# A change to a kernel

A Trainium2 kernel in raw Bass. Each change is traced through the code before it is run; then its result is given, and at the end why.

## The inputs

From the reference program:

~~~python
D_MODEL = 2048
BATCH = 1
SEQ = 128
DEPTH = 4
DEC_BATCH = 1
DEC_SEQ = 256
PAST_LEN = 128
GRID_W = 64
N_MIXERS = 3
N_A = (DEPTH + 2) // 3
N_B = (DEPTH + 1) // 3
N_C = DEPTH // 3
NORM_EPS = 1e-6
MLA_HEADS = 16
QK_NOPE = 128
QK_ROPE = 64
V_HEAD = 128
KV_LORA = 512
MLA_WIDTH = MLA_HEADS * V_HEAD
MLA_NQ = MLA_HEADS * (QK_NOPE + QK_ROPE)
MLA_IN = MLA_NQ + KV_LORA + QK_ROPE + MLA_WIDTH
ROPE_BASE = 10000.0
Q_BLOCK = 128
S5_WIDTH = D_MODEL
S5_GROUP = 16
S5_GROUPS = S5_WIDTH // S5_GROUP
S5_STATE = 64
DT_MIN = 1e-3
DT_MAX = 1e-1
GLA_HEADS = 4
GLA_DK = D_MODEL // 2 // GLA_HEADS
GLA_DV = D_MODEL // GLA_HEADS
GATE_RANK = 16
GATE_NORM = 16.0
GLA_CHUNK = 64
GLA_NK = GLA_HEADS * GLA_DK
GLA_NV = GLA_HEADS * GLA_DV
GLA_IN = 2 * GLA_NK + 2 * GLA_NV + 2 * GATE_RANK
kernel_name = "hybrid_diffusion_mla_s5_gla_step"
~~~

The reference program's inputs, by name, type and shape:

~~~text
x_prompt: float32 [1, 128, 2048]
x_sample: float32 [1, 256, 2048]
cache_mla_ckv: float32 [1, 2, 128, 512]
cache_mla_krope: float32 [1, 2, 128, 64]
state_s5: float32 [1, 1, 2, 128, 64, 2]
state_gla: float32 [1, 1, 2, 4, 256, 512]
c: float32 [1, 2048]
c_ctx: float32 [2048]
ada_w: float32 [4, 2048, 6144]
ada_b: float32 [4, 6144]
norm_pre: float32 [4, 2048]
norm_post: float32 [4, 2048]
mla_w_in: float32 [2, 2048, 5696]
mla_kv_norm: float32 [2, 512]
mla_w_ukv: float32 [2, 512, 4096]
mla_w_out: float32 [2, 2048, 2048]
s5_w_in: float32 [1, 2048, 4096]
s5_a_re: float32 [1, 2, 128, 64]
s5_a_im: float32 [1, 2, 128, 64]
s5_log_dt: float32 [1, 2, 128]
s5_b_re: float32 [1, 2, 128, 64, 16]
s5_b_im: float32 [1, 2, 128, 64, 16]
s5_c_re: float32 [1, 2, 128, 16, 64]
s5_c_im: float32 [1, 2, 128, 16, 64]
s5_d: float32 [1, 2048]
s5_w_glu: float32 [1, 2048, 2048]
s5_b_glu: float32 [1, 2048]
s5_w_out: float32 [1, 2048, 2048]
gla_w_in: float32 [1, 2048, 6176]
gla_w_g2: float32 [1, 2, 16, 1024]
gla_b_g: float32 [1, 2, 1024]
gla_norm: float32 [1, 512]
gla_w_out: float32 [1, 2048, 2048]
~~~

## The kernel

This version passes the check below. Parts that the changes do not touch are left out, as marked.

~~~python
from contextlib import ExitStack
import numpy as np
import concourse.bass as bass
from concourse import mybir
ALU = mybir.AluOpType
ACT = mybir.ActivationFunctionType
AX = mybir.AxisListType
F32 = mybir.dt.float32
U32 = mybir.dt.uint32
F32R = mybir.dt.float32r
P = 128
D = 2048
KT = D // P
CTX, LAT, PAST = 128, 256, 128
TOK = CTX + LAT
NT = TOK // P
COND = ((0, 0, CTX), (1, CTX, TOK))
TILE_COND = (0, 1, 1)
DEPTH = 4
EPS = 1e-6
GC = 512
HEADS, NOPE, ROPE, VH, LORA = 16, 128, 64, 128, 512
NQ = HEADS * (NOPE + ROPE)
KEYS = CTX + LAT + PAST
SM_SCALE = float(NOPE + ROPE) ** -0.5
ROPE_BASE, GRID_W = 10000.0, 64
SG, SC, SN, ST = 128, 16, 64, 8
SCH = TOK // ST
SCX = CTX // ST
GH, GDK, GDV, GRANK, GCH = 4, 256, 512, 16, 64
GATE_NORM = 16.0
ARENA = 23000
ADA_GROUPS = DEPTH * 12
# ... lines 34 to 57 left out
def layer_jobs(layers):
    jobs = []
    for l in layers:
        jobs += {
            0: [(f"q{l}", 8, 384), (f"ckv{l}", 1, GC), (f"krope{l}", 1, ROPE), (f"gate{l}", 4, GC), (f"ukv{l}", 2, GC),
                (f"out{l}", 4, GC)],
            1: [(f"{name}{l}", 4, GC) for name in ("u", "gate", "glu", "out")],
            2: [(f"q{l}", 2, GC), (f"k{l}", 2, GC), (f"v{l}", 4, GC), (f"r{l}", 4, GC), (f"glr{l}", 1, 2 * GRANK),
                (f"out{l}", 4, GC)],
        }[l % 3]
    return jobs
def first_groups(layers):
    first, n = {}, 0
    for name, groups in [(f"ada{l}{part}", 6) for l in range(DEPTH) for part in "ab"] + \
            [job[:2] for job in layer_jobs(layers)]:
        first[name] = n
        n += groups
    return first
def stage_list(layers):
# ... lines 77 to 81 left out
    for l in range(DEPTH):
        names += [f"ada{l}.{s}" for s in ("rows", "transposed", "ready")]
    kinds = {0: ("projected", "kv_rstd", "kv_normed", "kv_transposed", "kv_copied", "rotated", "roped", "attended", "split"),
             1: ("projected", "gate_parked", "contributions", "scanned", "mixed", "gated", "gated_y", "glu", "split"), 2: ("projected", "z0", "z_taken0", "z1", "z_taken1", "abs", "softplus", "log_gates", "attended", "split")}
    for l in layers:
        names += [f"norm{l}.{s}" for s in ("stats", "scales", "scaled", "turned0", "copied0", "turned1", "copied1", "split")]
        names += [f"mix{l}.{s}" for s in kinds[l % 3]]
        names += [f"out{l}.{s}" for s in ("gate", "gate_spread", "gate_copied", "projected", "stats", "rstd", "scaled",
                                          "added")]
    return names
def build(nc, ins, outs, consts, layers=range(DEPTH), dbg=None):
    ctx = ExitStack()
    with ctx:
        def sb(name, shape, dt=F32):
            return ctx.enter_context(nc.sbuf_tensor(name, shape, dt))
        def sem(name):
            return ctx.enter_context(nc.semaphore(name))
        raw = sb("raw", [P, 4, 4, GC])
        w_hi = sb("w_hi", [P, 2, 4, GC], F32R)
        w_lo = sb("w_lo", [P, 2, 4, GC], F32R)
        ident = sb("ident", [P, P])
        vecs = sb("vecs", [P, 4, P])
# ... lines 104 to 107 left out
        with nc.sbuf_tensor("hT_lo", [P, KT, TOK], F32R) as hT_lo, nc.sbuf_tensor("hT_hi", [P, KT, TOK], F32R) as hT_hi:
# ... lines 109 to 111 left out
        FIRST_GROUP = first_groups(layers)
        def nth(l):
            return sum(1 for m in layers if m < l and m % 3 == l % 3)
# ... lines 115 to 127 left out
        banks = [ctx.enter_context(nc.psum_tensor(f"bank{i}", [P, 512], F32)) for i in range(8)]
# ... lines 129 to 137 left out
        sums_taken = [sem("sums_taken0"), sem("sums_taken1")]
        stage_done = sem("stage_done")
        inputs_in = sem("inputs_in")
        small_in = sem("small_in")
# ... lines 142 to 145 left out
        stage_names = stage_list(layers)
        def after(name):
            return 3 * (stage_names.index(name) + 1)
        class Stages:
            def __init__(self, eng):
                self.eng, self.n = eng, 0
            def at(self, name):
                assert stage_names[self.n] == name, (stage_names[self.n], name)
                self.eng.drain().then_inc(stage_done, 1)
                self.n += 1
                self.eng.wait_ge(stage_done, 3 * self.n)
        def layer_chunk(g0, u, s):
            return 4 * (g0 + u - ADA_GROUPS) + s
        def load_group(sp, i, g0, u, src, cols):
            for s in range(4):
                if g0 < ADA_GROUPS:
                    sp.wait_ge(ada_used, i * 8 + (4 * (g0 + u) + s + 1))
                else:
                    sp.wait_ge(lo_ready, i * 8 + (layer_chunk(g0, u, s) + 1))
                sp.dma_start(raw[:, s, :, 0:cols], src(s, u)).then_inc(landed[s], 16)
        def loop_groups(eng, name, groups, body):
            g0 = FIRST_GROUP[name]
            if groups >= 4:
                with eng.Fori(0, groups // 2) as i:
                    for u in range(2):
                        body(i, g0, u)
            else:
                for g in range(groups):
                    body(0, g0, g)
        def load_job(sp, name, groups, weight, col0, cols=GC):
            wv = weight.rearrange("(s k p) n -> s p k n", k=4, p=P)
            def body(i, g0, u):
                load_group(sp, i, g0, u, lambda s, u: wv[s, :, :, bass.ds(i * (2 * GC) + (col0 + u * GC), cols)], cols)
            loop_groups(nc.sync, name, groups, body)
        def group_sums(pe, i, g0, u, tiles, cols=GC):
            half = (g0 + u) % 2
            pe.wait_ge(sums_taken[half], i * 2 + 2 * ((g0 + u) // 2 + 1))
            for s in range(4):
                pe.wait_ge(lo_ready, i * 8 + (layer_chunk(g0, u, s) + 5))
                for k in range(4):
                    kt = 4 * s + k
                    first, last = kt == 0, kt == KT - 1
                    if tiles is not None:
                        at = 0
                        for m, width in enumerate(tiles):
                            for n, (wp, hp) in enumerate(((w_hi, hT_hi), (w_hi, hT_lo), (w_lo, hT_hi))):
                                mm = nc.tensor.matmul(banks[4 * half + m][0:width, 0:TOK],
                                                      wp[:, s % 2, k, at:at + width], hp[:, kt, :],
                                                      start=(first and n == 0), stop=(last and n == 2))
                            at += width
                    else:
                        for t in range(NT):
                            for n, (hp, wp) in enumerate(((hT_hi, w_hi), (hT_hi, w_lo), (hT_lo, w_hi))):
                                mm = nc.tensor.matmul(banks[4 * half + t][:, 0:cols], hp[:, kt, t * P:(t + 1) * P],
                                                      wp[:, s % 2, k, 0:cols],
                                                      start=(first and n == 0), stop=(last and n == 2))
                mm.then_inc(chunk_used, 1)
            nc.tensor.drain().then_inc(sums_ready, 1)
        def ada_sums(pe, i, g0, u):
            half = (g0 + u) % 2
            pe.wait_ge(sums_taken[half], i * 2 + 2 * ((g0 + u) // 2 + 1))
            for s in range(4):
                pe.wait_ge(landed[s], i * 32 + 16 * (g0 + u + 1))
                for k in range(4):
                    kt = 4 * s + k
                    mm = nc.tensor.matmul(banks[4 * half][0:2, :], silu_c[:, kt, :], raw[:, s, k, :],
                                          start=(kt == 0), stop=(kt == KT - 1))
                mm.then_inc(ada_used, 1)
            nc.tensor.drain().then_inc(sums_ready, 1)
        jobs = layer_jobs(layers)
        def split_chunk(eng, i, g0, u, s, name, cols):
            n = layer_chunk(g0, u, s)
            if name[0] == "q" and cols == 384:
                parts = [(slice(0, 256), 0, NOPE), (slice(256, 384), NOPE, NOPE + ROPE)]
                src = raw[:, s, :, 0:cols].rearrange("p k (h n) -> p k h n", h=2)
                pick = lambda to, out, a, b: (to[:, s % 2, :, out].rearrange("p k (h n) -> p k h n", h=2), src[:, :, :, a:b])
            else:
                parts = [(slice(0, cols), 0, cols)]
                pick = lambda to, out, a, b: (to[:, s % 2, :, out], raw[:, s, :, a:b])
            if eng == "act":
# ... lines 226 to 230 left out
                nc.scalar.drain().then_inc(hi_ready, 1)
            else:
                nc.vector.wait_ge(hi_ready, i * 8 + (n + 1))
                for part in parts:
# ... lines 235 to 237 left out
        def split_next(eng, name):
            at = 0 if name is None else [j[0] for j in jobs].index(name) + 1
            if at < len(jobs):
                job, _, cols = jobs[at]
                split_chunk(eng, 0, FIRST_GROUP[job], 0, 0, job, cols)
        def stream(eng, name, write=None, share=1):
            unit = {"act": nc.scalar, "dve": nc.vector}[eng]
            g0 = FIRST_GROUP[name]
            _, groups, cols = [j for j in jobs if j[0] == name][0]
            def group(i, u, last):
                for s in range(1, 4):
                    split_chunk(eng, i, g0, u, s, name, cols)
                if last:
                    split_next(eng, name)
                else:
                    split_chunk(eng, i, g0, u + 1, 0, name, cols)
                if write:
                    unit.wait_ge(sums_ready, i * 2 + (g0 + u + 1))
                    half = (g0 + u) % 2
                    write(i, u, half)
                    unit.drain().then_inc(sums_taken[half], share)
            if groups > 4:
                with unit.Fori(0, groups // 2 - 1) as i:
                    for u in range(2):
                        group(i, u, False)
                done = groups - 2
            else:
                done = 0
            for g in range(done, groups):
                group(g // 2, g % 2, g == groups - 1)
        h_splits = {"act": 0, "dve": 0}
        def split_h(eng, quarters=range(4)):
            for q in quarters:
                k = slice(4 * q, 4 * q + 4)
                h_splits[eng] += 1
                if eng == "act":
                    nc.scalar.activation(hT_hi[:, k, :], h32[:, k, :], ACT.Copy)
                    nc.scalar.drain().then_inc(h_hi_ready, 1)
                else:
                    nc.vector.wait_ge(h_hi_ready, h_splits[eng])
                    nc.vector.tensor_tensor(hT_lo[:, k, :], h32[:, k, :], hT_hi[:, k, :], ALU.subtract)
        def act_copy(out, in_):
            return nc.scalar.activation(out, in_, ACT.Copy)
        VEC = {"c_ctx": (0, 0), "c": (0, 16), "b_glu": (0, 32), "d": (0, 48), "norm_pre": (0, 64),
# ... lines 282 to 284 left out
        def vec(name, at=0, n=16):
            tile_, col = VEC[name]
            return vecs[:, tile_, col + at:col + at + n]
# ... lines 288 to 322 left out
        INPUT_LOADS = 12
        rows_zero = sem("rows_zero")
        result_out = sem("result_out")
        MLA_LOADS = 7
        def pe_program(pe):
            st = Stages(nc.tensor)
            pe.wait_ge(inputs_in, 16 * INPUT_LOADS)
            pe_start(pe, st)
            pe_s5_basics(pe, st)
            for l in range(DEPTH):
                pe_ada(pe, st, l)
            for l in layers:
                pe_norm(pe, st, l)
                [pe_mla, pe_s5, pe_gla][l % 3](pe, st, l)
                pe_out(pe, st, l)
        def pe_start(pe, st):
            st.at(f"rows_in")
            for a in range(4):
                nc.tensor.transpose(banks[0][:, a * P:(a + 1) * P], rows_v[:, a, :], ident[:, :])
            st.at(f"rows_transposed")
            st.at(f"vectors_ready")
            st.at(f"silu_c")
        def pe_ada(pe, st, l):
            def body(i, g0, u):
                ada_sums(pe, i, g0, u)
            for part in range(2):
                loop_groups(nc.tensor, f"ada{l}{'ab'[part]}", 6, body)
                pe_s5_batch(pe, 2 * l + part)
            st.at(f"ada{l}.rows")
            for j in range(48):
                nc.tensor.transpose(banks[0][:, 2 * j:2 * j + 2], mrow[0:2, j * P:(j + 1) * P], ident[0:2, 0:2])
            st.at(f"ada{l}.transposed")
            st.at(f"ada{l}.ready")
        def pe_norm(pe, st, l):
            st.at(f"norm{l}.stats")
            st.at(f"norm{l}.scales")
            st.at(f"norm{l}.scaled")
            for half in range(2):
                for k in range(8 * half, 8 * half + 8):
                    for t in range(NT):
                        nc.tensor.transpose(banks[k % 8][:, t * P:(t + 1) * P], xn[:, t, k * P:(k + 1) * P],
                                            ident[:, :])
                st.at(f"norm{l}.turned{half}")
                st.at(f"norm{l}.copied{half}")
            st.at(f"norm{l}.split")
        def pe_out(pe, st, l):
# ... lines 369 to 375 left out
            st.at(f"out{l}.gate_copied")
            def body(i, g0, u):
                group_sums(pe, i, g0, u, None)
            loop_groups(nc.tensor, f"out{l}", 4, body)
# ... lines 380 to 385 left out
            def q_body(i, g0, u):
                group_sums(pe, i, g0, u, [P] * 3)
# ... lines 388 to 390 left out
            def gate_body(i, g0, u):
                group_sums(pe, i, g0, u, [P] * 4)
# ... lines 393 to 409 left out
        def seen(t):
            return (0, CTX) if t == 0 else (CTX, KEYS)
# ... lines 412 to 419 left out
        def split_pair(eng, l, pair):
            if pair < 8:
                split_chunk(eng, 0, FIRST_GROUP[f"ukv{l}"], pair // 4, pair % 4, f"ukv{l}", GC)
            else:
                split_next(eng, f"ukv{l}")
        def score_bank(h, t):
            return banks[2 * (h % 2) + (t == 2)][:, 384:512] if t == 0 else banks[2 * (h % 2) + (t == 2)][:, 0:384]
        def copy_piece(eng, l, pair, j):
            unit, copy = {"act": (nc.scalar, act_copy), "dve": (nc.vector, nc.vector.tensor_copy)}[eng]
            if j % 2 != (eng == "dve"):
                return
            unit.wait_ge(kv_ready, 32 * nth(l) + 4 * pair + j + 1)
            if j < 2:
                copy(kT[:, pair % 2, j, :], banks[7][:, :])
            else:
                t = 2 * (j - 2)
                copy(v_sb[:, pair % 2, t:t + 2, :], banks[7][:, :].rearrange("p (a b) -> p a b", a=2))
            unit.drain().then_inc(kv_copied, 1)
        def pe_attention(pe, st, l):
            base = 16 * nth(l)
            def piece(pair, j):
                n = 2 * base + 4 * pair + j
                if j == 0:
                    pe.wait_ge(lo_ready, layer_chunk(FIRST_GROUP[f"ukv{l}"], 0, pair) + 5)
                if n:
                    pe.wait_ge(kv_copied, n)
# ... lines 446 to 462 left out
            def scores(h):
                pe.wait_ge(kv_copied, 2 * base + 4 * (h // 2) + 2)
                if h >= 2:
                    pe.wait_ge(exps_ready, base + h - 1)
                for t in range(3):
                    a, b = seen(t)
                    out = score_bank(h, t)
                    nc.tensor.matmul(out, qn[:, h, t * P:(t + 1) * P], kT[:, (h // 2) % 2, h % 2, a:b],
                                     start=True, stop=False)
                    nc.tensor.matmul(out, qr[:, h // 2, t * P:(t + 1) * P], kr_pad[:, h % 2, a:b],
                                     start=False, stop=True)
                nc.tensor.drain().then_inc(scores_ready, 1)
# ... lines 475 to 518 left out
                    def write(i, u, half):
                        act_copy(mrow[0:2, bass.ds(i * 1024 + (part * 3072 + u * GC), GC)], banks[4 * half][0:2, :])
                    def take(i, g0, u):
                        act.wait_ge(sums_ready, i * 2 + (g0 + u + 1))
                        half = (g0 + u) % 2
                        write(i, u, half)
                        nc.scalar.drain().then_inc(sums_taken[half], 2)
# ... lines 526 to 559 left out
            def write(i, u, half):
                act_copy(o_sb[:, 0, bass.ds(i * 1024 + u * GC, GC)], banks[4 * half][:, :])
                act_copy(o_sb[:, 1, bass.ds(i * 1024 + u * GC, GC)], banks[4 * half + 1][:, :])
# ... lines 563 to 573 left out
            def q_write(i, u, half):
                act_copy(qn[:, bass.ds(i * 4 + 2 * u, 1), :], banks[4 * half][:, 0:TOK])
                act_copy(qn[:, bass.ds(i * 4 + 2 * u + 1, 1), :], banks[4 * half + 1][:, 0:TOK])
            stream("act", f"q{l}", q_write)
            act.wait_ge(x_saved, 16 * parked(l))
            def ckv_write(i, u, half):
                for t in range(NT):
                    act_copy(ckv_sb[:, t, :], banks[4 * half + t][:, :])
            stream("act", f"ckv{l}", ckv_write, share=2)
            stream("act", f"krope{l}")
            def gate_write(i, u, half):
                for m in range(4):
                    nc.scalar.activation(gateT[:, bass.ds(i * 8 + 4 * u + m, 1), :], banks[4 * half + m][:, 0:TOK], ACT.Silu)
# ... lines 587 to 602 left out
            def exps(h):
                act.wait_ge(maxes_ready, base + h + 1)
                for t in range(3):
                    a, b = seen(t)
                    nc.scalar.activation(p_sb[:, h % 2, t, 0:b - a], score_bank(h, t), ACT.Exp, scale=SM_SCALE,
                                         bias=mx[:, t:t + 1], accum_out=sm[:, t:t + 1])
                nc.scalar.drain().then_inc(exps_ready, 1)
# ... lines 610 to 678 left out
            def write(i, u, half):
                nc.vector.tensor_copy(o_sb[:, 2, bass.ds(i * 1024 + u * GC, GC)], banks[4 * half + 2][:, :])
# ... lines 681 to 694 left out
            def q_write(i, u, half):
                nc.vector.tensor_copy(qr[:, bass.ds(i * 2 + u, 1), :], banks[4 * half + 2][:, 0:TOK])
# ... lines 697 to 699 left out
            def krope_write(i, u, half):
                for t in range(NT):
                    for d in range(2):
                        nc.vector.tensor_copy(kr_sb[:, t, d * ROPE:(d + 1) * ROPE], banks[4 * half + t][:, 0:ROPE])
# ... lines 704 to 734 left out
            def maxes(h):
                dve.wait_ge(scores_ready, base + h + 1)
                for t in range(3):
                    nc.vector.reduce_max(mx[:, 4 + t:5 + t], score_bank(h, t), AX.X)
                nc.vector.drain()
                nc.vector.tensor_scalar(mx[:, 0:3], mx[:, 4:7], -SM_SCALE, None, ALU.mult)
                nc.vector.drain().then_inc(maxes_ready, 1)
            def normalize(h):
                dve.wait_ge(exps_ready, base + h + 1)
                nc.vector.reciprocal(sm[:, 4:7], sm[:, 0:3])
                nc.vector.drain()
                for t in range(3):
                    a, b = seen(t)
                    p = p_sb[:, h % 2, t, 0:b - a]
                    nc.vector.tensor_scalar(p, p, sm[:, 4 + t:5 + t], None, ALU.mult)
                nc.vector.drain().then_inc(probs_ready, 1)
            def gate_head(h):
                dve.wait_ge(heads_ready, base + h + 1)
                nc.vector.tensor_tensor(h32[:, h, :], banks[6][:, 0:TOK], gateT[:, h, :], ALU.mult)
                nc.vector.drain().then_inc(heads_done, 1)
# ... lines 755 to 801 left out
        def g_gate(h, d):
            return h32[:, 4 * h + 2 * d:4 * h + 2 * d + 2, :]
# ... lines 804 to 820 left out
        def g_steps(d):
            c = [("c", 0, b) for b in ((0, 1), (1, 0))[d]]
            l_ = [("l", t, b) for t in ((1, 2), (2, 1))[d] for b in ((0, 1), (1, 0))[d]]
            order = [c[0], l_[0], c[1], l_[1], l_[2], l_[3]]
            return [(k, t, b, (k, t, b) in (c[0], l_[0]), (k, t, b) == l_[-1]) for k, t, b in order]
        UPD = 5
        def pe_gla(pe, st, l):
            for name, groups in (("q", 2), ("k", 2)):
                def body(i, g0, u):
                    group_sums(pe, i, g0, u, [P] * 4)
                loop_groups(nc.tensor, f"{name}{l}", groups, body)
            def v_body(i, g0, u):
                group_sums(pe, i, g0, u, None)
            loop_groups(nc.tensor, f"v{l}", 4, v_body)
            def r_body(i, g0, u):
                group_sums(pe, i, g0, u, [P] * 4)
# ... lines 837 to 906 left out
        def act_gla(act, st, l):
            for name, dst in (("q", g_q), ("k", g_k)):
                def write(i, u, half, dst=dst):
                    for m in range(2):
                        act_copy(dst[:, 4 * u + m, :], banks[4 * half + m][:, 0:TOK])
                stream("act", f"{name}{l}", write)
            def v_write(i, u, half):
                for t in range(2):
                    act_copy(g_v[:, t, bass.ds(i * 1024 + u * GC, GC)], banks[4 * half + t][:, :])
            stream("act", f"v{l}", v_write)
            def r_write(i, u, half):
                for m in range(4):
                    nc.scalar.activation(g_r[:, bass.ds(i * 8 + 4 * u + m, 1), :], banks[4 * half + m][:, 0:TOK], ACT.Silu)
# ... lines 920 to 930 left out
            S = 1.0 / GATE_NORM
# ... lines 932 to 964 left out
                def write(i, u, half, dst=dst):
                    for m in range(2, 4):
                        nc.vector.tensor_copy(dst[:, 4 * u + m, :], banks[4 * half + m][:, 0:TOK])
                stream("dve", f"{name}{l}", write)
            def v_write(i, u, half):
                nc.vector.tensor_copy(g_v[:, 2, bass.ds(i * 1024 + u * GC, GC)], banks[4 * half + 2][:, :])
            stream("dve", f"v{l}", v_write)
            def glr_write(i, u, half):
                nc.vector.tensor_copy(g_glr[0:2 * GRANK, :], banks[4 * half][0:2 * GRANK, 0:TOK])
# ... lines 974 to 992 left out
            def cumulate(n):
                b, way = g_gate(n // 2, n % 2), slice(None, None, (1, -1)[n % 2])
                for j in range(2):
                    nc.vector.tensor_tensor_scan(b[:, j, way], g_edge, b[:, j, way], 0.0, ALU.mult, ALU.add)
# ... lines 997 to 1057 left out
        def parked(l):
            return sum(1 for m in layers if m <= l)
        def park_x(pool, l):
            pool.wait_ge(stage_done, after(f"norm{l}.stats"))
            nc.gpsimd.dma_start(x_dram.rearrange("t p d -> p t d"), x).then_inc(x_saved, 16)
            pool.wait_ge(x_saved, 16 * parked(l))
        def fetch_x(pool, l):
            pool.wait_ge(stage_done, after(f"mix{l}.split"))
            nc.gpsimd.dma_start(x, x_dram.rearrange("t p d -> p t d")).then_inc(x_back, 16)
        def pool_gla(pool, l):
            pool.wait_ge(stage_done, after(f"norm{l}.copied1"))
            nc.gpsimd.memset(g_w2[0:2 * GRANK, :, :], 0.0).then_inc(g_w2_zero, 1)
            pool.wait_ge(g_w2_zero, 1)
# ... lines 1071 to 1074 left out
            nc.gpsimd.dma_start(g_gamma, w["gla_norm"][0:1, :].broadcast_to([P, GDV])).then_inc(g_small, 16)
            pool.wait_ge(stage_done, after(f"mix{l}.log_gates"))
            for n in range(2 * GH):
                h, d = n // 2, n % 2
# ... lines 1079 to 1086 left out
        def pool_store_state(pool, n):
            pool.wait_ge(g_state_new, UPD * n + 3)
            nc.gpsimd.dma_start(outs[5][0, 0, n % 2, n // 2].rearrange("(a p) v -> p a v", p=P), g_sc)\
                .then_inc(g_ctx_stored, 16)
        g_w2_zero = sem("g_w2_zero")
        x_dram = nc.dram_tensor("x_saved_dram", (NT, P, D), F32, kind="Internal").ap()
# ... lines 1093 to 1095 left out
        DG = P
# ... lines 1097 to 1111 left out
        def row(n, k=1):
            return rowt[:, n * P:(n + k) * P]
# ... lines 1114 to 1128 left out
        wbt_dram = nc.dram_tensor("s5_in_dram", (16, P, 2048), F32, kind="Internal").ap()
        ca_dram = nc.dram_tensor("s5_out_dram", (8, P, 2, 8, 2, 128), F32, kind="Internal").ap()
        k_dram = nc.dram_tensor("s5_k_dram", (8, ST, SC, 16, 128), F32, kind="Internal").ap()
        ud_dram = nc.dram_tensor("s5_u_dram", (D, TOK), F32, kind="Internal").ap()
        gate_dram = nc.dram_tensor("s5_gate_dram", (P, KT * TOK), F32, kind="Internal").ap()
        def pool_s5_basics(pool):
            pool.wait_ge(stage_done, after("silu_c"))
            ld = lambda dst, src: nc.gpsimd.dma_start(dst, src).then_inc(s5_loaded, 16)
            ld(a_re, w["s5_a_re"].rearrange("b d (g h) n -> (b d g) (h n)", h=2))
            ld(a_im, w["s5_a_im"].rearrange("b d (g h) n -> (b d g) (h n)", h=2))
            ld(dt2, w["s5_log_dt"].rearrange("b d (g h) -> (b d g) h", h=2))
            for r, (bn, cn) in enumerate((("s5_b_re", "s5_c_re"), ("s5_b_im", "s5_c_im"))):
                ld(rowb[:, r, :], w[bn].rearrange("b d (g h) n p -> (b d g) (h n p)", h=2))
                for d in range(2):
                    ld(rowc[:, r, d, :, :], w[cn][0, d].rearrange("(t g) p n -> (g p) t n", g=8))
            for g2 in range(2):
                ld(diag[16 * g2:16 * g2 + 16, :], consts["ident"][0:16, 0:16])
# ... lines 1146 to 1203 left out
        def cmul(out_re, out_im, ar_, ai_, br, bi, t):
            v = nc.vector
            v.tensor_tensor(out_re, ar_, br, ALU.mult)
            v.tensor_tensor(t, ai_, bi, ALU.mult)
            v.drain()
            v.tensor_tensor(out_re, out_re, t, ALU.subtract)
            v.tensor_tensor(out_im, ar_, bi, ALU.mult)
            v.drain()
            v.tensor_tensor(t, ai_, br, ALU.mult)
            v.drain()
            v.tensor_tensor(out_im, out_im, t, ALU.add)
            v.drain()
        TWO_PI = 2 * np.pi
        PI_HI = float(np.float32(6.28125))
        PI_MID = float(np.float32(TWO_PI - 6.28125))
        PI_LO = float(np.float32(TWO_PI - 6.28125 - np.float64(np.float32(TWO_PI - 6.28125))))
        ROUND = float(np.float32(1.5 * 2 ** 23))
        PI_IN = float(np.nextafter(np.float32(np.pi), np.float32(0)))
# ... lines 1222 to 1276 left out
                def pow_(r, k0, k):
                    return pr[:, r, k0:k0 + k, :]
                def rep_(r):
                    return pr[:, r, by:by + 1, :].broadcast_to([P, n, P])
# ... lines 1281 to 1312 left out
                def powers(r, ks, n):
                    return pw[:, r, ks, g0:g0 + 8].rearrange("p k g -> p g k").unsqueeze(3).broadcast_to([P, 8, n, SC])
# ... lines 1315 to 1343 left out
        K_BANKS = (6, 7)
        TURN_BANKS = (1, 2, 3, 5)
# ... lines 1346 to 1366 left out
        def act_s5_batch(act, b):
            for g in range(8):
                act.wait_ge(s5_turned, 8 * b + g + 1)
                if b and g == 0:
                    act.wait_ge(s5_stored, 16 * S5_STORES * b)
                act_copy(wbt[:, g, :, :, :].rearrange("p h c n -> p c h n"),
                         banks[TURN_BANKS[g % 4]][:, :].rearrange("p (c h n) -> p c h n", c=4, h=2))
                nc.scalar.drain().then_inc(s5_turned_copied, 1)
        def pool_s5_batch(pool, b):
            st_ = lambda dst, src: nc.gpsimd.dma_start(dst, src).then_inc(s5_stored, 16)
            pool.wait_ge(s5_ready, b + 1)
            for r in range(2):
                for d in range(2):
                    q0 = (1, 0)[d]
                    st_(ca_dram[b, :, d, :, r, :], ca[:, r, d, :, q0 * SC:q0 * SC + 128])
            pool.wait_ge(s5_turned_copied, 8 * b + 8)
            wf = wbt[:, :, :, :, :].rearrange("p g h c n -> p (g h c n)")
            for k in range(2):
                st_(wbt_dram[2 * b + k], wf[:, k * 2048:(k + 1) * 2048])
            pool.wait_ge(s5_k_done, b + 1)
            for j in range(ST):
                for h in range(2):
                    st_(k_dram[b, j, :, h::2, :], kw[16 * h:16 * h + 16, :, (7 - j) * SC:(7 - j) * SC + 128])
            pool.wait_ge(s5_stored, 16 * S5_STORES * (b + 1))
        hs_ = view(0, 2, 49, DG)
        s5_gateT = view(0, KT, TOK)
        s5_uT = view(6144, KT, TOK)
        SCE = SCH + 2
# ... lines 1395 to 1401 left out
        st_out = st_rows
        wk = [x_words[:, n * 3072:n * 3072 + 2048] for n in range(2)]
        cak = [x_words[:, n * 2048:(n + 1) * 2048].rearrange("p (d c n) -> p d c n", d=2, c=4) for n in range(2)]
        tk = [x_words[:, 4096 + n * 1024:5120 + n * 1024].rearrange("p (g n) -> p g n", g=8) for n in range(2)]
        u_parked = sem("u_parked")
        gate_parked = sem("gate_parked")
# ... lines 1408 to 1410 left out
        h0_in = sem("h0_in")
        wk_in = [sem("wk_in0"), sem("wk_in1")]
        cak_in = [sem("cak_in0"), sem("cak_in1")]
        tk_in = [sem("tk_in0"), sem("tk_in1")]
        cak_zero = sem("cak_zero")
        s_ready = sem("s_ready")
        s_copied = sem("s_copied")
        s_turned = sem("s_turned")
        s_taken = sem("s_taken")
        y_ready = sem("y_ready")
        y_copied = sem("y_copied")
        y_turned = sem("y_turned")
        y_taken = sem("y_taken")
        state_stored = sem("state_stored")
        def pool_s5(pool, l):
            pool.wait_ge(stage_done, after(f"norm{l}.copied1"))
            nc.gpsimd.dma_start(st_rows, w["state_s5"].rearrange("a b d (g h) n r -> (a b d g) (h n r)", h=2))\
                .then_inc(h0_in, 16)
            nc.gpsimd.memset(s5_u[:, :, SCH:SCE], 0.0).then_inc(u_zero, 1)
            pool.wait_ge(u_evacuated, 2)
            nc.gpsimd.dma_start(ud_dram.rearrange("(k p) n -> p k n", p=P), s5_uT).then_inc(u_parked, 16)
            pool.wait_ge(u_parked, 16)
            pool.wait_ge(u_zero, 1)
            for rows, col, tok in ((slice(112, 128), SCH, 0), (slice(0, 16), SCH + 1, CTX - 1)):
                at = tok % ST * SCH + tok // ST
                nc.gpsimd.dma_start(s5_u[rows, :, col:col + 1],
                                    ud_dram[:, at:at + 1].rearrange("(g p) c -> p g c", p=SC),
                                    allow_slow_non_contiguous=True).then_inc(u_in, 16)
            for j in range(ST):
                nc.gpsimd.dma_start(s5_u[16 * j:16 * j + 16, :, 0:SCH],
                                    ud_dram[:, j * SCH:(j + 1) * SCH].rearrange("(g p) c -> p g c", p=SC))\
                    .then_inc(u_in, 16)
            pool.wait_ge(stage_done, after(f"mix{l}.projected"))
            nc.gpsimd.dma_start(gate_dram, s5_gateT.rearrange("p a b -> p (a b)")).then_inc(gate_parked, 16)
            for k in range(16):
                if k >= 2:
                    pool.wait_ge(s_copied, 4 * (k - 1))
                nc.gpsimd.dma_start(wk[k % 2], wbt_dram[k]).then_inc(wk_in[k % 2], 16)
            pool.wait_ge(stage_done, after(f"mix{l}.contributions"))
            for n in range(2):
                nc.gpsimd.memset(cak[n], 0.0).then_inc(cak_zero, 1)
            pool.wait_ge(cak_zero, 2)
            for m in range(32):
                if m >= 2:
                    pool.wait_ge(y_ready, m - 1)
                for d in range(2):
                    for h in range(2):
                        rows = slice(64 * h, 64 * h + 64)
                        g = 2 * (m % 4)
                        nc.gpsimd.dma_start(cak[m % 2][rows, d, :, 128 * h:128 * h + 128],
                                            ca_dram[m // 4, rows, d, g:g + 2, :, :].rearrange("p g r n -> p (g r) n"))\
                            .then_inc(cak_in[m % 2], 16)
                if m % 2 == 0:
                    k = m // 2
                    if k >= 2:
                        pool.wait_ge(y_ready, 2 * (k - 1))
                    nc.gpsimd.dma_start(tk[k % 2].rearrange("p g n -> p (g n)"),
                                        k_dram[k // 2, :, :, 8 * (k % 2):8 * (k % 2) + 8, :]
                                        .rearrange("j p g n -> (j p) (g n)")).then_inc(tk_in[k % 2], 16)
            pool.wait_ge(stage_done, after(f"mix{l}.mixed"))
            nc.gpsimd.dma_start(s5_gateT.rearrange("p a b -> p (a b)"), gate_dram).then_inc(gate_back, 16)
            pool.wait_ge(stage_done, after(f"mix{l}.gated"))
            nc.gpsimd.dma_start(outs[4].rearrange("a b d (g h) n r -> (a b d g) (h n r)", h=2), st_rows)\
                .then_inc(state_stored, 16)
            pool.wait_ge(state_stored, 16)
        u_evacuated = sem("u_evacuated")
        def pe_s5(pe, st, l):
            for name in ("u", "gate"):
                def body(i, g0, u):
                    group_sums(pe, i, g0, u, [P] * 4)
                loop_groups(nc.tensor, f"{name}{l}", 4, body)
            st.at(f"mix{l}.projected")
            pe.wait_ge(h0_in, 16)
            for r in range(2):
                nc.tensor.transpose(banks[7][:, r * P:(r + 1) * P], st_rows[:, r::2], ident[:, :])
            st.at(f"mix{l}.gate_parked")
            pe.wait_ge(u_in, 16 * (ST + 2))
            for gp in range(64):
                k = gp // 4
                pe.wait_ge(wk_in[k % 2], 16 * (k // 2 + 1))
                if gp >= 2:
                    pe.wait_ge(s_copied, gp - 1)
                for h in range(2):
                    g = 2 * (gp % 4) + h
                    nc.tensor.matmul(banks[gp % 2][0:SCE, h * 256:(h + 1) * 256], s5_u[:, 2 * gp + h, :],
                                     wk[k % 2][:, g * 256:(g + 1) * 256], start=True, stop=True)
                nc.tensor.drain().then_inc(s_ready, 1)
                if gp:
                    pe_turn_contributions(pe, gp - 1)
            pe_turn_contributions(pe, 63)
            st.at(f"mix{l}.contributions")
            st.at(f"mix{l}.scanned")
            for k in range(16):
                pe.wait_ge(tk_in[k % 2], 16 * (k // 2 + 1))
                for half in range(2):
                    m = 2 * k + half
                    pe.wait_ge(cak_in[half], 16 * 4 * (k + 1))
                    if k:
                        pe.wait_ge(y_copied, m - 1)
                    for a in range(2):
                        gp = 2 * m + a
                        out = banks[half][0:SCH, a * 256:(a + 1) * 256]
                        for r in range(2):
                            for d in range(2):
                                nc.tensor.matmul(out, hs_[:, r, 0:SCH, d * 64 + gp], cak[half][:, d, 2 * a + r, :],
                                                 start=(r == 0 and d == 0), stop=False, skip_group_check=True)
                        for h in range(2):
                            nc.tensor.matmul(out[:, h * 128:(h + 1) * 128], s5_u[:, 2 * gp + h, 0:SCH],
                                             tk[k % 2][:, 4 * half + 2 * a + h, :], start=False, stop=True,
                                             skip_group_check=True)
                    nc.tensor.drain().then_inc(y_ready, 1)
                if k:
                    pe_turn_outputs(pe, k - 1)
            pe_turn_outputs(pe, 15)
            for r in range(2):
                nc.tensor.transpose(banks[7][:, r * P:(r + 1) * P], hs_[:, r, 48, :], ident[:, :])
            st.at(f"mix{l}.mixed")
            st.at(f"mix{l}.gated")
            st.at(f"mix{l}.gated_y")
            def glu_body(i, g0, u):
                group_sums(pe, i, g0, u, [P] * 4)
            loop_groups(nc.tensor, f"glu{l}", 4, glu_body)
            st.at(f"mix{l}.glu")
            st.at(f"mix{l}.split")
        def pe_turn_contributions(pe, gp):
            pe.wait_ge(s_copied, gp + 1)
            if gp >= 4 and gp % 2 == 0:
                pe.wait_ge(s_taken, gp // 2 - 1)
            for c in range(4):
                at = (gp % 2) * 256 + c * SCE
                nc.tensor.transpose(banks[2 + (gp // 2) % 2][:, at:at + SCE], s_cols[0:SCE, gp % 2, c * P:(c + 1) * P],
                                    ident[0:SCE, 0:SCE])
            if gp % 2:
                nc.tensor.drain().then_inc(s_turned, 1)
        def pe_turn_outputs(pe, k):
            pe.wait_ge(y_copied, 2 * k + 2)
            if k >= 2:
                pe.wait_ge(y_taken, k - 1)
            for j in range(ST):
                nc.tensor.transpose(banks[2 + k % 2][:, j * SCH:(j + 1) * SCH], y_cols[0:SCH, k % 2, j, :],
                                    ident[0:SCH, 0:SCH])
            nc.tensor.drain().then_inc(y_turned, 1)
        def act_s5(act, st, l):
            def u_write(i, u, half):
                for m in range(2):
                    act_copy(s5_uT[:, bass.ds(i * 8 + 4 * u + m, 1), :].rearrange("p a (j c) -> p (a j) c", j=ST),
                             banks[4 * half + m][:, 0:TOK].rearrange("p (c j) -> p j c", j=ST))
            stream("act", f"u{l}", u_write)
            nc.scalar.drain().then_inc(u_evacuated, 1)
            def gate_write(i, u, half):
                for m in range(4):
                    nc.scalar.activation(s5_gateT[:, bass.ds(i * 8 + 4 * u + m, 1), :], banks[4 * half + m][:, 0:TOK], ACT.Silu)
            stream("act", f"gate{l}", gate_write, share=2)
            st.at(f"mix{l}.projected")
            act.wait_ge(gate_parked, 16)
            st.at(f"mix{l}.gate_parked")
            for gp in range(64):
# ... lines 1568 to 1570 left out
                act_copy(s_cols[0:SCE, gp % 2, :].rearrange("p (c h n) -> p h c n", c=4, h=2),
                         banks[gp % 2][0:SCE, :].rearrange("p (h c n) -> p h c n", h=2, c=4))
                nc.scalar.drain().then_inc(s_copied, 1)
            st.at(f"mix{l}.contributions")
            st.at(f"mix{l}.scanned")
            for k in range(16):
                for half in range(2):
                    act.wait_ge(y_ready, 2 * k + half + 1)
                    if k >= 2:
                        act.wait_ge(y_turned, k - 1)
# ... lines 1581 to 1590 left out
            def glu_write(i, u, half):
                for m in range(4):
                    nc.scalar.activation(s5_z[:, bass.ds(i * 8 + 4 * u + m, 1), :], banks[4 * half + m][:, 0:TOK],
                                         ACT.Sigmoid, bias=glu_bias(i, u, m))
# ... lines 1595 to 1600 left out
        def glu_bias(i, u, m):
            return vecs[:, 0, bass.ds(i * 8 + (32 + 4 * u + m), 1)]
        def act_take_outputs(act, k):
            act.wait_ge(y_turned, k + 1)
            nc.scalar.activation(h32[:, k, :].rearrange("p (c j) -> p j c", j=ST),
                                 banks[2 + k % 2][:, 0:TOK].rearrange("p (j c) -> p j c", j=ST), ACT.Gelu_apprx_tanh)
            nc.scalar.drain().then_inc(y_taken, 1)
        def dve_s5(dve, st, l):
            v = nc.vector
            def u_write(i, u, half):
                for m in range(2, 4):
                    v.tensor_copy(s5_uT[:, bass.ds(i * 8 + 4 * u + m, 1), :].rearrange("p a (j c) -> p (a j) c", j=ST),
                                  banks[4 * half + m][:, 0:TOK].rearrange("p (c j) -> p j c", j=ST))
# ... lines 1614 to 1641 left out
            for s in range(SCH - SCX - 1):
# ... lines 1643 to 1657 left out
                for d in range(2):
                    dd = slice(64 * d, 64 * d + 64)
                    dst = [(SCX + s + 1, s + 1), (SCH - 2 - s, SCX - 2 - s)][d][0:1 + both]
                    for n, b in enumerate(dst):
# ... lines 1662 to 1671 left out
            st.at(f"mix{l}.gated_y")
            stream("dve", f"glu{l}")
            st.at(f"mix{l}.glu")
            for q in range(4):
                k = slice(4 * q, 4 * q + 4)
                v.tensor_tensor(h32[:, k, :], s5_z[:, k, :], s5_gateT[:, k, :], ALU.mult)
                v.drain().then_inc(h_ready, 1)
            split_h("dve")
            st.at(f"mix{l}.split")
        def pool_program(pool):
# ... lines 1682 to 1708 left out
            for l in layers:
# ... lines 1710 to 1716 left out
                fetch_x(pool, l)
            pool.wait_ge(stage_done, after(stage_names[-1]))
            nc.gpsimd.dma_start(outs[0].rearrange("b t d -> (b t) d"), x[:, 0, :]).then_inc(result_out, 16)
            nc.gpsimd.dma_start(outs[1].rearrange("b (a t) d -> (b t) a d", t=P), x[:, 1:3, :]).then_inc(result_out, 16)
            pool.wait_ge(result_out, 32)
        def pool_mla(pool, l):
            j = l // 3
            pool.wait_ge(stage_done, after(f"norm{l}.copied1"))
            nc.gpsimd.dma_start(ckv_sb[:, 3, :], w["cache_mla_ckv"][0, j]).then_inc(small_in, 16)
            for d in range(2):
# ... lines 1727 to 1730 left out
            nc.gpsimd.dma_start(swap_t, consts["rope_swap"]).then_inc(small_in, 16)
            pool.wait_ge(stage_done, after(f"mix{l}.kv_normed"))
            nc.gpsimd.dma_start(outs[2][0, j], ckv_sb[:, 0, :]).then_inc(stored, 16)
            nc.gpsimd.dma_start(outs[3][0, j], kr_sb[:, 0, 0:ROPE]).then_inc(stored, 16)
            pool.wait_ge(stored, 32 * (nth(l) + 1))
        def sp_program(sp):
            for l in range(DEPTH):
                for part in range(2):
                    load_job(sp, f"ada{l}{'ab'[part]}", 6, w["ada_w"][l], part * 6 * GC)
            sp.wait_ge(ada_used, 4 * (ADA_GROUPS + 1))
            for l in layers:
                j = l // 3
                if l % 3 == 0:
                    w_in = w["mla_w_in"][j]
                    wv = w_in.rearrange("(s k p) n -> s p k n", k=4, p=P)
                    def body(i, g0, u):
                        load_group(sp, i, g0, u, lambda s, u: wv[s, :, :, bass.ds(i * 768 + u * 384, 384)], 384)
                    loop_groups(nc.sync, f"q{l}", 8, body)
                    load_job(sp, f"ckv{l}", 1, w_in, NQ)
                    load_job(sp, f"krope{l}", 1, w_in, NQ + LORA, ROPE)
                    load_job(sp, f"gate{l}", 4, w_in, NQ + LORA + ROPE)
                    uk = w["mla_w_ukv"][j].rearrange("(k p) n -> p k n", p=P)
                    for g in range(2):
                        load_group(sp, 0, FIRST_GROUP[f"ukv{l}"], g,
                                   lambda s, u: uk[:, :, (4 * u + s) * GC:(4 * u + s + 1) * GC], GC)
                    load_job(sp, f"out{l}", 4, w["mla_w_out"][j], 0)
                if l % 3 == 1:
                    load_job(sp, f"u{l}", 4, w["s5_w_in"][j], 0)
                    load_job(sp, f"gate{l}", 4, w["s5_w_in"][j], D)
                    load_job(sp, f"glu{l}", 4, w["s5_w_glu"][j], 0)
                    load_job(sp, f"out{l}", 4, w["s5_w_out"][j], 0)
                if l % 3 == 2:
                    w_in = w["gla_w_in"][j]
                    load_job(sp, f"q{l}", 2, w_in, 0)
                    load_job(sp, f"k{l}", 2, w_in, GH * GDK)
                    load_job(sp, f"v{l}", 4, w_in, 2 * GH * GDK)
                    load_job(sp, f"r{l}", 4, w_in, 2 * GH * GDK + D)
                    load_job(sp, f"glr{l}", 1, w_in, 2 * GH * GDK + 2 * D, 2 * GRANK)
                    load_job(sp, f"out{l}", 4, w["gla_w_out"][j], 0)
        block.tensor(pe_program)
        block.scalar(act_program)
        block.vector(dve_program)
        block.gpsimd(pool_program)
        block.sync(sp_program)
_INS = ["x_prompt", "x_sample", "cache_mla_ckv", "cache_mla_krope", "state_s5", "state_gla", "c", "c_ctx",
        "ada_w", "ada_b", "norm_pre", "norm_post", "mla_w_in", "mla_kv_norm", "mla_w_ukv", "mla_w_out",
        "s5_w_in", "s5_a_re", "s5_a_im", "s5_log_dt", "s5_b_re", "s5_b_im", "s5_c_re", "s5_c_im",
        "s5_d", "s5_w_glu", "s5_b_glu", "s5_w_out", "gla_w_in", "gla_w_g2", "gla_b_g", "gla_norm", "gla_w_out"]
_OUTS = [(1, CTX, D), (1, LAT, D), (1, 2, CTX, LORA), (1, 2, CTX, ROPE), (1, 1, 2, SG, SN, 2), (1, 1, 2, GH, GDK, GDV)]
def kernel(**inputs):
    import concourse.bacc as _bacc
    from concourse.bass_utils import run_bass_kernel_spmd
    arrays = {n: np.ascontiguousarray(inputs[n]) for n in _INS}
    nc = _bacc.Bacc("TRN2", target_bir_lowering=False, num_devices=1)
    constants = shape_constants()
    ins = {n: nc.dram_tensor(f"in_{n}", arrays[n].shape, F32, kind="ExternalInput").ap() for n in _INS}
    cs = {n: nc.dram_tensor(f"const_{n}", a.shape, F32, kind="ExternalInput").ap() for n, a in constants.items()}
    outs = [nc.dram_tensor(f"out_{i}", shape, F32, kind="ExternalOutput").ap() for i, shape in enumerate(_OUTS)]
# ... lines 1789 to 1793 left out
~~~

## The check

Each version is built for the chip and then run in the instruction-level simulator with its race detector on. The run must end, and the outputs must be finite and agree with the reference within bounds. A version can fail by a data race, a semaphore race, a deadlock, NaN or inf, wrong values, a read of memory that it has not written, or a refusal by the build. The simulator fills memory that was never written with NaN and refuses most reads of bytes that still belong to an earlier tile. The race detector takes semaphore waits and drains, with what follows from them, as order. Queue order serves between TensorE's matmuls and transposes, except in the row-tile case below; on another engine it does not order a compute instruction's write after an earlier compute instruction's read, whatever the distance. It also counts as data races, when nothing orders them, two engines on one PSUM bank and 32-partition quadrant, reads included; two matmuls from different row tiles of one tiling mode into one bank and quadrant; and two Pool instructions in which different Q7 cores both read or both write the same 16 partitions, the cores being counted from each operand's start partition. A wait on an engine's compute instruction covers its earlier compute instructions. Most reads of SBUF or PSUM bytes last written under another tensor's name are refused, padding included.

## Change 1, to the kernel above

~~~diff
--- before.py
+++ after.py
@@ -172,11 +172,15 @@
             else:
                 for g in range(groups):
                     body(0, g0, g)
-        def load_job(sp, name, groups, weight, col0, cols=GC):
+        def load_job(sp, name, groups, weight, col0, cols=GC, only=None):
             wv = weight.rearrange("(s k p) n -> s p k n", k=4, p=P)
             def body(i, g0, u):
                 load_group(sp, i, g0, u, lambda s, u: wv[s, :, :, bass.ds(i * (2 * GC) + (col0 + u * GC), cols)], cols)
-            loop_groups(nc.sync, name, groups, body)
+            if only is None:
+                loop_groups(nc.sync, name, groups, body)
+            else:
+                for g in only:
+                    body(g // 2, FIRST_GROUP[name], g % 2)
         def group_sums(pe, i, g0, u, tiles, cols=GC):
             half = (g0 + u) % 2
             pe.wait_ge(sums_taken[half], i * 2 + 2 * ((g0 + u) // 2 + 1))
@@ -1442,37 +1446,40 @@
                     .then_inc(u_in, 16)
             pool.wait_ge(stage_done, after(f"mix{l}.projected"))
             nc.gpsimd.dma_start(gate_dram, s5_gateT.rearrange("p a b -> p (a b)")).then_inc(gate_parked, 16)
-            for k in range(16):
-                if k >= 2:
-                    pool.wait_ge(s_copied, 4 * (k - 1))
-                nc.gpsimd.dma_start(wk[k % 2], wbt_dram[k]).then_inc(wk_in[k % 2], 16)
             pool.wait_ge(stage_done, after(f"mix{l}.contributions"))
             for n in range(2):
                 nc.gpsimd.memset(cak[n], 0.0).then_inc(cak_zero, 1)
-            pool.wait_ge(cak_zero, 2)
-            for m in range(32):
-                if m >= 2:
-                    pool.wait_ge(y_ready, m - 1)
-                for d in range(2):
-                    for h in range(2):
-                        rows = slice(64 * h, 64 * h + 64)
-                        g = 2 * (m % 4)
-                        nc.gpsimd.dma_start(cak[m % 2][rows, d, :, 128 * h:128 * h + 128],
-                                            ca_dram[m // 4, rows, d, g:g + 2, :, :].rearrange("p g r n -> p (g r) n"))\
-                            .then_inc(cak_in[m % 2], 16)
-                if m % 2 == 0:
-                    k = m // 2
-                    if k >= 2:
-                        pool.wait_ge(y_ready, 2 * (k - 1))
-                    nc.gpsimd.dma_start(tk[k % 2].rearrange("p g n -> p (g n)"),
-                                        k_dram[k // 2, :, :, 8 * (k % 2):8 * (k % 2) + 8, :]
-                                        .rearrange("j p g n -> (j p) (g n)")).then_inc(tk_in[k % 2], 16)
             pool.wait_ge(stage_done, after(f"mix{l}.mixed"))
             nc.gpsimd.dma_start(s5_gateT.rearrange("p a b -> p (a b)"), gate_dram).then_inc(gate_back, 16)
             pool.wait_ge(stage_done, after(f"mix{l}.gated"))
             nc.gpsimd.dma_start(outs[4].rearrange("a b d (g h) n r -> (a b d g) (h n r)", h=2), st_rows)\
                 .then_inc(state_stored, 16)
             pool.wait_ge(state_stored, 16)
+        def sp_s5(sp, l):
+            sp.wait_ge(stage_done, after(f"mix{l}.projected"))
+            for k in range(16):
+                if k >= 2:
+                    sp.wait_ge(s_copied, 4 * (k - 1))
+                nc.sync.dma_start(wk[k % 2], wbt_dram[k]).then_inc(wk_in[k % 2], 16)
+            sp.wait_ge(stage_done, after(f"mix{l}.contributions"))
+            sp.wait_ge(cak_zero, 2)
+            for m in range(32):
+                if m >= 2:
+                    sp.wait_ge(y_ready, m - 1)
+                for d in range(2):
+                    for h in range(2):
+                        rows = slice(64 * h, 64 * h + 64)
+                        g = 2 * (m % 4)
+                        nc.sync.dma_start(cak[m % 2][rows, d, :, 128 * h:128 * h + 128],
+                                            ca_dram[m // 4, rows, d, g:g + 2, :, :].rearrange("p g r n -> p (g r) n"))\
+                            .then_inc(cak_in[m % 2], 16)
+                if m % 2 == 0:
+                    k = m // 2
+                    if k >= 2:
+                        sp.wait_ge(y_ready, 2 * (k - 1))
+                    nc.sync.dma_start(tk[k % 2].rearrange("p g n -> p (g n)"),
+                                        k_dram[k // 2, :, :, 8 * (k % 2):8 * (k % 2) + 8, :]
+                                        .rearrange("j p g n -> (j p) (g n)")).then_inc(tk_in[k % 2], 16)
         u_evacuated = sem("u_evacuated")
         def pe_s5(pe, st, l):
             for name in ("u", "gate"):
@@ -1757,7 +1764,9 @@
                 if l % 3 == 1:
                     load_job(sp, f"u{l}", 4, w["s5_w_in"][j], 0)
                     load_job(sp, f"gate{l}", 4, w["s5_w_in"][j], D)
-                    load_job(sp, f"glu{l}", 4, w["s5_w_glu"][j], 0)
+                    load_job(sp, f"glu{l}", 4, w["s5_w_glu"][j], 0, only=(0,))
+                    sp_s5(sp, l)
+                    load_job(sp, f"glu{l}", 4, w["s5_w_glu"][j], 0, only=(1, 2, 3))
                     load_job(sp, f"out{l}", 4, w["s5_w_out"][j], 0)
                 if l % 3 == 2:
                     w_in = w["gla_w_in"][j]
~~~

### Trace

**Step 1. The hunks in order.**
- `load_job` gains `only=None`. With a tuple it unrolls `body(g // 2, FIRST_GROUP[name], g % 2)` in place of `loop_groups`. It touches `raw`, `landed`, `lo_ready`.
- `pool_s5` loses the `wk` loop (16 DMAs), `pool.wait_ge(cak_zero, 2)`, and the `cak`/`tk` loop (128 + 16 DMAs), with their waits on `s_copied` and `y_ready`. It keeps the two memsets of `cak`.
- New `sp_s5` issues those DMAs on the sync queue. It waits on `projected`, then `contributions`, then `cak_zero`.
- `sp_program` loads glu group 0, runs `sp_s5`, then loads glu groups 1, 2 and 3.

**Step 2. Do the indices of the unrolled glu load agree with the loop?** The old loop has i = 0..1 and u = 0..1, with column `i*1024 + u*512`. The new calls are g=0 → (0,0) column 0; g=1 → (0,1) column 512; g=2 → (1,0) column 1024; g=3 → (1,1) column 1536. The wait value `i*8 + layer_chunk(g0,u,s)+1` gives offsets 0, 4, 8, 12, the same as before. Python integers already go through this body in the `groups < 4` branch of `loop_groups`. The columns and thresholds agree.

**Step 3. Does holding back groups 1–3 deadlock?** The last gate group runs `split_next(eng, name)`, which splits glu group 0 chunk 0. That must land before ACT and DVE reach `st.at(f"mix{l}.projected")`. Group 0 is issued before `sp_s5`. Its four loads need `lo_ready` at n+1, which, against the consumer threshold n+5, means that the chunk four places earlier has been split. Those are gate group 3 chunks 0..3, all split before `split_next`. SP then reaches the `projected` wait without depending on itself. Group 1 chunk 0 is first needed inside `stream(..., "glu")`, after `mixed` and `gated_y`. SP has left `sp_s5` once `y_ready` reaches 30, which PE supplies. No cycle appears there.

**Step 4. The wk ring.** Trips k=0 and 1 are free. Trip 2 waits `s_copied >= 4`, trip 8 waits 28, trip 15 waits 56. `s_copied` 4 means that ACT copied pairs 0..3, and each copy follows `s_ready`, incremented by a PE drain after the matmuls that read `wk[0]`. Slot 0 is therefore free for k=2, and only one load per `wk_in` semaphore is in flight. PE waits `16 * (k // 2 + 1)`, which is 16 at k=0 and 128 at k=15. The counts agree.

**Step 5. The cak and tk rings.** At m=2, `y_ready >= 1` means that PE finished m=0; at m=31 the value is 30. Four DMAs give 64 per trip against `16 * 4 * (k + 1)`. For `tk`, k=2 waits `y_ready >= 2` and k=15 waits 28. SP waits `cak_zero` 2, so the memsets precede its cak writes. The memsets themselves wait on `contributions`, by which time PE has consumed every `wk`. `tk[0]` at words 4096–5119 overlaps `wk[1]` (3072–5119), and the same stage closes that.

**Step 6. Are the DRAM sources ordered before SP's reads?** `wbt_dram`, `ca_dram` and `k_dram` are written by Pool DMAs, and `pool_s5_batch` ends in a wait for all of `s5_stored`. ACT waits `x_saved` in the layer 0 MLA program. That DMA is issued by Pool in `park_x`; the call sites are in the left-out part of `pool_program`, but the batches belong to the ada phase. If the batches precede the layer loop, as the PE program has it, the chain reaches layer 1's `projected`. This appears closed.

**Step 7. Is the sync queue legal for these operands?** The transfers are plain, with runs of 128 floats or longer, and neither transpose nor accumulate. The declaration of `x_words` is left out, so a cast cannot be excluded by a printed line, but the printed DRAM side is F32 and nothing shows a cast.

**Step 8. What did the wk loads rely on when Pool issued them?** `wk` lives in `x_words`, the words 0–2047 and 3072–5119 per partition, 6144 words being the size of `x` (3 × 2048). Before the mixer, `park_x` issues `dma_start(x_dram..., x).then_inc(x_saved, 16)`, and only Pool follows with `pool.wait_ge(x_saved, 16 * parked(l))`. Previously Pool also issued the wk loads, so that wait stood in front of them. SP now has only `sp.wait_ge(stage_done, after(f"mix{l}.projected"))`. The question is whether that stage implies the park DMA has finished reading `x`.

**Step 9. Following the stage.** Each stage is three increments, from PE, ACT and DVE. For layer 1:
- PE up to `projected` runs only `group_sums`, which waits on `sums_taken` and `lo_ready`. Its `h0_in` wait comes after the stage.
- ACT runs the u and gate streams, waiting on `landed` and `sums_ready`. `act.wait_ge(gate_parked, 16)` comes after the stage.
- PE waits `u_in` only after `gate_parked`.

All the printed waits that come through Pool follow `projected`. In the MLA layer ACT has its own `act.wait_ge(x_saved, 16 * parked(l))` before `ckv_write`, which suggests that the norm stages do not already give that order. `act_norm`, `dve_norm` and the DVE lines before its `projected` are partly left out; nothing printed there waits for `x_saved`.

**Step 10. Does a queue supply the order?** The park is on Pool's queue and the wk load on SP's. The Trainium skill's DMA page says that nothing orders DMAs across the engines, and that the completion semaphore is the ordering available. SP waits on `x_saved` nowhere. The read of `x` by the park and the write of `wk[0]` into the same words therefore have no printed order for layer 1. In time the park would normally be finished, but the detector counts order, not time.

**Step 11. Do the remaining loads share this?** The cak and tk loads follow `contributions`. PE reaches that after `u_in`, from Pool DMAs issued after the `x_saved` wait, so they are ordered. `fetch_x` waits `mix.split`, after PE's waits on the loads. Only the first wk loads, k=0 and k=1, are exposed; later ones follow `s_copied`, which follows `u_in` through PE.

**Step 12. Forecast.** The loop counts, rings and glu split hold. The fault met first should be a data race in SBUF: SP's write of `wk[0]` or `wk[1]` against the parked read of `x`, because the `x_saved` wait stayed on Pool. The doubt is an unprinted wait in the norm or DVE code.

Verdict before the run: it fails with a data race (chance of passing: 31 in 100).

### Result

The version passed the check.

## Why change 1 passed

A near version deadlocked:

~~~text
DeadlockException: Deadlock detected!
simulate(): machine quiescent with 6 timeline(s) still parked — deadlock:
  Core 0: SP waits for ACT, ACT waits for SP.
  The program has branches, so an instruction said to be still to come may never run.
  Core 0: SP is stuck at I-21741 (DMACopy, kernel.py:1459): stage_done (Sem113) is 232 and must be >= 234. ACT I-14090 (Drain, just after kernel.py:1565) would add 1, but comes 8 instructions after I-14081, where ACT is stuck; 202 more instructions would add to it.
[cut]
~~~

From that version to this one:

~~~diff
--- before.py
+++ after.py
@@ -173,9 +173,13 @@
                 for g in range(groups):
                     body(0, g0, g)
-        def load_job(sp, name, groups, weight, col0, cols=GC):
+        def load_job(sp, name, groups, weight, col0, cols=GC, only=None):
             wv = weight.rearrange("(s k p) n -> s p k n", k=4, p=P)
             def body(i, g0, u):
                 load_group(sp, i, g0, u, lambda s, u: wv[s, :, :, bass.ds(i * (2 * GC) + (col0 + u * GC), cols)], cols)
-            loop_groups(nc.sync, name, groups, body)
+            if only is None:
+                loop_groups(nc.sync, name, groups, body)
+            else:
+                for g in only:
+                    body(g // 2, FIRST_GROUP[name], g % 2)
         def group_sums(pe, i, g0, u, tiles, cols=GC):
             half = (g0 + u) % 2
@@ -1761,6 +1765,7 @@
                     load_job(sp, f"u{l}", 4, w["s5_w_in"][j], 0)
                     load_job(sp, f"gate{l}", 4, w["s5_w_in"][j], D)
+                    load_job(sp, f"glu{l}", 4, w["s5_w_glu"][j], 0, only=(0,))
                     sp_s5(sp, l)
-                    load_job(sp, f"glu{l}", 4, w["s5_w_glu"][j], 0)
+                    load_job(sp, f"glu{l}", 4, w["s5_w_glu"][j], 0, only=(1, 2, 3))
                     load_job(sp, f"out{l}", 4, w["s5_w_out"][j], 0)
                 if l % 3 == 2:
~~~

The easiest place to break is the hand-over from the gate projection to glu. `stream("act", f"gate{l}", gate_write, share=2)` calls `split_next(eng, name)` in its last group, before that group's write; this splits chunk 0 of glu group 0 before ACT can reach `st.at(f"mix{l}.projected")`. SP must therefore have issued that load before it waits for `projected` in `sp_s5`. The line `only=(0,)` ahead of `sp_s5(sp, l)` does this. Its chunk 0 load needs only gate group 3's chunk 0 to be split, which the same stream does earlier.

The near version put all glu loads after `sp_s5`. SP stood at `stage_done` 232 against 234: one of the stage's three increments was in. ACT was stuck 8 instructions before the Drain that would add another, likely waiting in `split_chunk` for the unissued load; DVE, which waits on `hi_ready` from ACT, likely withheld the third.

Groups 1 to 3 can wait: they are first split inside the glu stream, and SP leaves `sp_s5` once `y_ready` reaches 30. The `wk`, `cak` and `tk` rings keep their former waits.

The deciding rule comes from the code: an engine must not wait for a stage that needs a load still behind it in its own program. The message confirms the cycle.

On a chip. No chip run of this version is shown, and a pass in the simulator leaves that open.

The trace in hindsight. Step 3 closed the real risk correctly; step 12 kept that result but forecast a race from steps 8 to 10, and that forecast was false. Step 8 takes `x_words` to be the words of `x` because 6144 is 3 × 2048; no printed line declares that overlay. Step 9 says "nothing printed there waits for `x_saved`" and step 10 makes that a missing order, although step 9 itself names norm and DVE lines on the way to `projected` that are not printed. An absence in an excerpt was counted as a fault.

What the print does show is that `projected` collects increments from PE, ACT and DVE, so a wait on any one of them orders SP as well; the suspicion should have stayed open, with the forecast resting on step 3. The passing version has no race reported there. Whether the words overlap, and if they do which line orders the park before the first `wk` loads, is not shown by the run. The Trainium skill's statement that DMAs are not ordered across engines is sound; it does not show that the stage lacks the order. The counts in steps 4 and 5 recount correctly.

To carry over. When DMA issue moves to a queue that also prefetches weights, check which prefetch the other engines consume before the stage that the moved code waits for, and see that it is issued ahead of that wait.
